# A change to a kernel

A Trainium2 kernel in raw Bass. Each change is traced through the code before it is run; then its result is given, and at the end why.

## The inputs

From the reference program:

~~~python
D_MODEL = 1024
BATCH = 1
SEQ = 256
DEPTH = 2
HEAD_DIM = 64
MEM_LEN = 256
MEM_HEADS = 4
MEM_WIDTH = MEM_HEADS * HEAD_DIM
MIX_WIDTH = D_MODEL
CONV_CH = MIX_WIDTH - MEM_WIDTH
CONV_WIDTH = 31
SWA_Q_HEADS = 12
SWA_KV_HEADS = 4
SWA_GROUP = SWA_Q_HEADS // SWA_KV_HEADS
SWA_Q_WIDTH = SWA_Q_HEADS * HEAD_DIM
SWA_KV_WIDTH = SWA_KV_HEADS * HEAD_DIM
WINDOW = 128
BLOCK = 128
D_FF_DENSE = 2816
N_EXPERTS = 8
TOP_K = 2
D_FF_EXPERT = 3584
N_EVEN = (DEPTH + 1) // 2
N_ODD = DEPTH // 2
RMS_EPS = 1e-6
LN_EPS = 1e-5
ALIBI_MAX_BIAS = 8.0
NEG_INF = -1e30
ROT_DIM = HEAD_DIM // 4
ROPE_THETA = 500000.0
DIL_GROUPS = ((128, 1), (512, 4), (2048, 16))
HEADS_PER_DIL_GROUP = 2
N_HEADS_A = len(DIL_GROUPS) * HEADS_PER_DIL_GROUP
N_HEADS_B = 6
N_HEADS_M = 4
MOBA_BLOCK = 256
MOBA_TOPK = 3
MOBA_Q_CHUNK = 32
N_MEM = 256
D_FF = 4 * D_MODEL
N_BRANCH = 3
WIDTH_A = N_HEADS_A * HEAD_DIM
WIDTH_A_OUT = HEADS_PER_DIL_GROUP * HEAD_DIM
WIDTH_B = N_HEADS_B * HEAD_DIM
def setup_inputs(seed=0):
    out = dict(first_inputs(seed))
    for name, value in second_inputs(seed + 1).items():
        if name != "x":
            out[name + "_2"] = value
    return out
def setup_inputs(seed=0):
    import zlib
    import numpy as np
    out = dict(_drawn_inputs(seed))
    spreads = {}
    factors = {'mem_norm_g': 4.192,
     'mem_k_norm_g': 8.0,
     'cv_memq_norm_g': 8.0,
     'sw_q_norm_g': 3.449,
     'sw_k_norm_g': 3.804,
     'sw_memq_norm_g': 8.0,
     'norm_mix_2': 3.961,
     'norm_mem_2': 8.0}
    for name, (base, spread) in spreads.items():
        noise = np.random.default_rng([zlib.crc32(name.encode()), seed]).standard_normal(out[name].shape)
        drawn = base * np.exp(spread * noise) if base else spread * noise
        out[name] = jnp.asarray(drawn.astype(out[name].dtype))
    for name, factor in factors.items():
        out[name] = (out[name] * factor).astype(out[name].dtype)
    return out
~~~

## The kernel

This version passes the check below. Parts that the changes do not touch are left out, as marked.

~~~python
import numpy as np
import concourse.bass as bass
from concourse import mybir
from contextlib import ExitStack
F32, F32R, I32 = mybir.dt.float32, mybir.dt.float32r, mybir.dt.int32
ACT, ALU, AX = mybir.ActivationFunctionType, mybir.AluOpType, mybir.AxisListType
P = 128
T = 2
S = T * P
D = 1024
KD = D // P
HD = 64
# ... lines 13 to 19 left out
NE, FFE = 8, 3584
KE = FFE // P
# ... lines 22 to 64 left out
SLOTS_MEM = [(6, 1), (8, 1)]
SLOTS_SWA = [(0, 1), (2, 1), (4, 1), (6, 1), (8, 1), (0, 1), (2, 1), (4, 1)]
# ... lines 67 to 75 left out
def build(nc, d):
    ctx = ExitStack()
    with ctx:
# ... lines 79 to 106 left out
        chi = sb("chi", [P, KD, S], F32R, region + 45056)
        clo = sb("clo", [P, KD, S], F32R, region + 53248)
# ... lines 109 to 114 left out
        hn = sb("hn", [P, T, D], F32)
# ... lines 116 to 140 left out
        def score_tile(slot):
            if slot < TILES_SMX:
                return SMX[:, slot]
            return hn[:, :, :].rearrange("p t n -> p (t n)")[:, (slot - 6) * 512:(slot - 5) * 512].rearrange(
# ... lines 145 to 206 left out
        A, B = Signals("a_"), Signals("b_")
# ... lines 208 to 257 left out
        s_y2 = sem("s_y2")
# ... lines 259 to 316 left out
        def _(e):
# ... lines 318 to 345 left out
            def expert_panel(expert, panel, slot, split):
                e.wait_ge(A.lo, split)
                e.dma_start(deep[:, slot, :], d["wm"][bass.ds(expert * PANELS_M + panel, 1)].rearrange("a p n -> p (a n)")
# ... lines 349 to 363 left out
            panels(B, lambda i: d["w2"][i], SLOTS)
            with e.Fori(0, 2 * PANELS_B // SLOTS - 1) as k:
                for i in range(SLOTS):
                    e.wait_ge(B.lo, k * SLOTS + (SLOTS + i + 1))
                    e.dma_start(raw[:, i, :], d["w2"][bass.ds(k * SLOTS + (SLOTS + i), 1)].rearrange("a p n -> p (a n)")
# ... lines 369 to 371 left out
            for t in range(T):
                e.wait_ge(B.nhn, t + 1)
                e.dma_start(hout[:, t, :], hn[:, t, :]).then_inc(s_out, 16)
# ... lines 375 to 419 left out
        def _(e):
# ... lines 421 to 432 left out
            def chunk(w, np_, last):
                w.n["p"] += np_
                split_to(w, min(w.n["p"] + LOOK, last))
                w.n["g"] += 1
# ... lines 437 to 487 left out
            def attention(w, pairs, slots, out=output_bank, between=lambda s: None):
# ... lines 489 to 516 left out
                def pair_out(i):
                    e.wait_ge(w.s.oturn, w.at("o", 1))
                    act(chi[:, pairs[i][3], :], out(w, w.n["o"])[:, S:2 * S], ACT.Copy).then_inc(w.s.ohi, 1)
# ... lines 520 to 547 left out
            act(hn[:, 1, :], h[:, 1, :], ACT.Copy, scale=norm_cols(w, 1)[:, 1:2]).then_inc(s_xr, 1)
# ... lines 549 to 568 left out
            chunk(w, 4, last)
# ... lines 570 to 594 left out
            chunk(w, 4, last)
# ... lines 596 to 601 left out
            for c in range(3):
                e.wait_ge(s_lsc, c + 1)
                for k in (2 * c, 2 * c + 1):
                    act(chi[:, k, :], cacc[:, k, :], ACT.Silu, scale=sp("lng", k, 1), bias=sp("lnb", k, 1))
# ... lines 606 to 617 left out
            for c in range(FF1 // 256):
                chunk(w, 4, last)
# ... lines 620 to 626 left out
            chunk(w, FF1 // 256, last)
            turned_early(w, lambda k: sp("swn", k, 1))
            chunk(w, FF1 // 256, last)
            turned_late(w, lambda k: sp("swn", k, 1))
            squares(w, h, (s_h, 4))
            for c in range(3):
                chunk(w, 4, last)
# ... lines 634 to 639 left out
            chunk(w, 4, last)
            turned_early(w, lambda k: sp("swf", k, 1))
            chunk(w, 4, last)
# ... lines 643 to 650 left out
            act(stat[:, 128:144], stat[:, 128:144], ACT.Exp).then_inc(s_ra, 1)
            e.wait_ge(s_tab, 1)
            turns = e.value_load(tab[0:1, 0:1], min_val=1, max_val=2)
            def gathered_hi(q):
                for k in (2 * q, 2 * q + 1):
                    i = act(xhi[:, k, 0:P], SC[k // 4][:, (k % 4) * P:(k % 4 + 1) * P], ACT.Copy, scale=sp("swf", k, 1))
                i.then_inc(s_xhi, 1)
            def hidden_hi(c):
                e.wait_ge(w.s.tdone, w.at("t", 1))
                bank = TB[w.n["t"] % 2][:, :].rearrange("p (a s) -> p a s", s=P)
                act(mhi[:, 2 * c:2 * c + 4, :], bank, ACT.Copy).then_inc(w.s.thi, 1)
                w.n["t"] += 1
            last = 1 << 30
            e.wait_ge(s_gat, 1)
            for q in range(4):
                gathered_hi(q)
            w.ring = (deep, s_deep, PANELS_A)
            split_to(w, w.n["p"] + LOOK)
            with e.Fori(0, turns) as it:
                w.loop(it, PER_TURN)
                for x in range(TURN):
                    for c in range(FFE // 256):
                        chunk(w, 4, last)
                        complete(w)
                        g = w.n["g"] - 1
                        e.wait_ge(s_act, it * (TURN * 14) + (x * 14 + FF1 // 256 + max(c - 1, 0)))
                        act(sg[:, c % 2, 0:256], L[2 * (g % 2)][:, 0:256], ACT.Silu).then_inc(s_silu, 1)
                        if c >= 2 and c % 2 == 0:
                            hidden_hi(c - 2)
                        if c == 3:
                            e.wait_ge(w.s.tdone, w.at("t", 1))
                            act(selT[:, :, 0:HD], TB[w.n["t"] % 2][:, 0:S].rearrange("p (t s) -> p t s", t=T)[:, :, 0:HD],
                                ACT.Copy).then_inc(w.s.thi, 1)
                            w.n["t"] += 1
                    split_to(w, w.n["p"] + 6)
                    hidden_hi(FFE // 256 - 2)
                    split_to(w, w.n["p"] + GATHER_AT + SLOTS)
                    e.wait_ge(s_gat, it * TURN + (x + 2))
                    for q in range(4):
                        gathered_hi(q)
                        split_to(w, w.n["p"] + GATHER_AT + SLOTS + q + 1)
                    for c in range(2):
                        chunk(w, KE // 2, last)
                        complete(w)
                        g = w.n["g"] - 1
                        act(outhi[:, c, :], L[2 * (g % 2)][:, :], ACT.Copy).then_inc(s_oh, 1)
                w.end("pgt")
            w.after(turns)
            w = Walk(e, B, B.va)
            for l in range(2):
                w.layer(l)
                last = 2 * PANELS_B
                split_to(w, LOOK)
                e.wait_ge(s_par, l + 1)
                turned(w, lambda k: n2[:, k:k + 1], chi)
                e.wait_ge(s_h, turns * (2 * TURN) + 8)
                turned_early(w, lambda k: n2[:, 8 + k:9 + k])
                chunk(w, 4, last)
                turned_late(w, lambda k: n2[:, 8 + k:9 + k])
                squares(w, h, (s_res, l * 4 + 0 + 4))
                for c in range(11):
                    chunk(w, 4, last)
                    if c >= 5:
                        complete(w)
                        g = w.n["g"] - 1
                        e.wait_ge(w.s.free, w.at("g", 1))
                        for t in range(T):
                            i = act(gates[:, t, (c - 5) * 512:(c - 4) * 512], L[2 * (g % 2) + t][:, :], ACT.Sigmoid,
                                    scale=norm_cols(w, 1)[:, t:t + 1])
                        i.then_inc(w.s.free, 1)
                head_rows(w, [(mkT[:, :, :], 2, 1.0)] + [(qkT[:, a[0]:a[-1] + 1, :], len(a), 0.125 if kind == "q" else 1.0)
                                                for a, kind in GROUPS2])
# ... lines 723 to 729 stand in the diff
                turned_late(w, None)
                chunk(w, 4, last)
                turned_early(w, lambda k: n2[:, 16 + k:17 + k], x2hi)
                chunk(w, 4, last)
                turned_late(w, lambda k: n2[:, 16 + k:17 + k], x2hi)
                squares(w, h, (s_res, l * 4 + 2 + 4))
                for c in range(8):
                    chunk(w, 4, last)
                    complete(w)
                    if c == 0:
                        e.wait_ge(w.s.nss, w.n["n"])
                    g = w.n["g"] - 1
                    for b in range(2):
                        n = 2 * c + b
                        if n >= 2:
                            e.wait_ge(s_l2, l * 16 + n - 1)
                        act(sg[:, b, :], L[2 * (g % 2) + b][:, :], ACT.Relu).then_inc(s_r2, 1)
                    for b in range(2):
                        n = 2 * c + b
                        e.wait_ge(s_q2, l * 16 + n + 1)
                        act(fhi[:, 4 * c + 2 * b:4 * c + 2 * b + 2, :],
                            sg[:, b, :].rearrange("p (a s) -> p a s", s=S), ACT.Copy).then_inc(s_h2, 1)
                for c in range(2):
                    chunk(w, 16, last)
            e.wait_ge(s_res, 11)
            for t in range(T):
                act(junk[:, t, 0:512], h[:, t, 0:512], ACT.Square, accum_out=stat[:, 16 + 4 * t:17 + 4 * t])
            for t in range(T):
                e.wait_ge(s_row, t + 1)
                act(junk[:, t, 512:D], h[:, t, 512:D], ACT.Square, accum_out=stat[:, 17 + 4 * t:18 + 4 * t]
                    ).then_inc(s_sq, 1)
        @block.vector
        def _(e):
            v = nc.vector
            def split_to(w, target):
                while w.split < target:
                    p = w.split
                    w.split += 1
                    q = p + 1
                    slots, loaded, first = w.ring
                    e.wait_ge(w.s.hi, q if w.it is None else w.it * w.per["p"] + q)
                    v.tensor_tensor(wlo[:, p % SLOTS, :], slots[:, (p - first) % len(loaded), :], whi[:, p % SLOTS, :].bitcast(F32),
                                    ALU.subtract).then_inc(w.s.lo, 1)
            def chunk(w, np_, last):
                w.n["p"] += np_
                split_to(w, min(w.n["p"] + LOOK, last))
                e.wait_ge(w.s.used, w.at("p", SLOTS))
                e.wait_ge(w.s.free, w.at("g", 2))
                w.n["g"] += 1
                return L[2 * ((w.n["g"] - 1) % 2)], L[2 * ((w.n["g"] - 1) % 2) + 1]
            def settled(w, np_):
                w.n["p"] += np_
                e.wait_ge(w.s.used, w.at("p", SLOTS))
                e.wait_ge(w.s.free, w.at("g", 2))
                w.n["g"] += 1
                return L[2 * ((w.n["g"] - 1) % 2)], L[2 * ((w.n["g"] - 1) % 2) + 1]
            def mean_square(w):
                e.wait_ge(w.s.nss, w.at("n", 1))
                v.tensor_scalar(norm_cols(w), norm_cols(w), 1.0 / D, EPS, ALU.mult, ALU.add).then_inc(w.s.nms, 1)
                w.n["n"] += 1
            def scaled_rows(w, dst, src):
                mean_square(w)
                e.wait_ge(w.s.nr, w.n["n"])
                for t in range(T):
                    i = v.tensor_scalar(dst[:, t, :], src[:, t, :], norm_cols(w, 1)[:, t:t + 1], None, ALU.mult)
                i.then_inc(w.s.nhn, 1)
            def norm_rows(w, src, gain):
                scaled_rows(w, hn, src)
                turned(w, gain)
            def turned(w, gain, out=None):
                for q in range(4):
                    turned_group(w, q, gain, out)
# ... lines 802 to 820 left out
            def head_norm(w, sq, rows, c, n):
                head_sums(w, sq, c, n)
                head_scale(w, rows, c, n, w.n["h"] - 1)
# ... lines 824 to 832 left out
            def head_scale(w, rows, c, n, norm_index):
                e.wait_ge(w.s.hr, norm_index + 1)
                for t in range(T):
                    x = rows[:, t, :].rearrange("p (a k) -> p a k", k=HD)
# ... lines 837 to 852 left out
            def attention(w, pairs, slots, out=output_bank, scored=None, between=None):
# ... lines 854 to 890 left out
                def scaled(i):
# ... lines 892 to 897 left out
                    rows = [P, T, 2, HD]
                    v.tensor_tensor(att[:, w.n["u"] % 2, :].rearrange("p (t x k) -> p t x k", t=T, x=2),
                                    out(w, w.n["u"])[:, 0:S].rearrange("p (t x k) -> p t x k", t=T, x=2),
                                    den.rearrange("p (x t) -> p t x", t=T).unsqueeze(3).to_broadcast(rows), ALU.mult
                                    ).then_inc(w.s.scaled, 1)
                    w.n["u"] += 1
                def pair_out(i):
                    tile = pairs[i][4]
                    e.wait_ge(w.s.ohi, w.at("o", 1))
                    v.tensor_tensor(clo[:, tile, :], out(w, w.n["o"])[:, S:2 * S], chi[:, tile, :].bitcast(F32), ALU.subtract
# ... lines 908 to 931 left out
            def add_rows(w, banks, n, done):
                for t in range(T):
                    x = h[:, t, n * 512:(n + 1) * 512]
                    i = v.tensor_tensor(x, banks[t][:, :], x, ALU.add)
# ... lines 936 to 954 left out
            v.tensor_scalar(hn[:, 0, :], h[:, 0, :], norm_cols(w, 1)[:, 0:1], None, ALU.mult).then_inc(s_xr, 1)
# ... lines 956 to 984 left out
            def tapped_chunk(n):
# ... lines 986 to 990 left out
                return chunk(w, 4, last)
            def glu(c, banks):
                e.wait_ge(s_sig, c + 1)
                for f in range(2):
                    i = v.scalar_tensor_tensor(u[:, 2 * c + f, PAD:PAD + S], banks[0][:, f * S:(f + 1) * S],
# ... lines 996 to 1011 left out
            banks = settled(w, 2)
            for t in range(T):
                w.link(v.tensor_copy(z[:, t, 0:256], banks[t][:, 0:256]))
# ... lines 1015 to 1022 left out
            banks = settled(w, 4)
            e.wait_ge(w.s.nr, 2)
            for t in range(T):
                i = v.tensor_scalar(mkv[:, t, :], banks[t][:, :], norm_cols(w, 1)[:, t:t + 1], None, ALU.mult)
# ... lines 1027 to 1060 left out
            for c in range(3):
                e.wait_ge(s_lhi, c + 1)
                v.tensor_tensor(clo[:, 2 * c:2 * c + 2, :], cacc[:, 2 * c:2 * c + 2, :],
                                chi[:, 2 * c:2 * c + 2, :].bitcast(F32), ALU.subtract).then_inc(s_llo, 1)
            attention(w, memory, SLOTS_MEM, lone_output, None, lambda s: split_to(w, w.n["p"] + 4 + s))
            banks = settled(w, 6)
            add_rows(w, banks, 0, s_h)
# ... lines 1068 to 1082 left out
            for c in range(FF1 // 256):
                banks = chunk(w, 4, last)
# ... lines 1085 to 1088 left out
                v.tensor_tensor(pair(x), pair(banks[0][:, :]), per_token, ALU.mult).then_inc(s_gr, 1)
                w.link(v.tensor_tensor(pair(y), pair(banks[1][:, :]), per_token, ALU.mult))
# ... lines 1091 to 1098 left out
            add_rows(w, chunk(w, FF1 // 256, last), 0, s_h)
            turned_early(w, lambda k: sp("swn", k, 1))
            add_rows(w, chunk(w, FF1 // 256, last), 1, s_h)
# ... lines 1102 to 1106 left out
            for c in range(3):
                banks = chunk(w, 4, last)
                e.wait_ge(w.s.nr, w.n["n"])
                for t in range(T):
                    i = v.tensor_scalar(z[:, t, c * 512:(c + 1) * 512], banks[t][:, :], norm_cols(w, 1)[:, t:t + 1], None,
# ... lines 1112 to 1127 left out
            add_rows(w, chunk(w, 4, last), 0, s_h)
            turned_early(w, lambda k: sp("swf", k, 1))
            add_rows(w, chunk(w, 4, last), 1, s_h)
# ... lines 1131 to 1145 left out
            R = scratch
# ... lines 1147 to 1183 left out
            before = R[:, 384:448].rearrange("p (a b) -> p a b", b=NE)
            w.link(v.tensor_tensor(before, nj.unsqueeze(1).to_broadcast([P, NE, NE]), low, ALU.mult))
            w.link(v.reduce_sum(first, before, axis=AX.X))
# ... lines 1187 to 1247 left out
            with e.Fori(0, turns) as it:
                w.loop(it, PER_TURN)
                for x in range(TURN):
                    for c in range(FFE // 256):
                        banks = chunk(w, 4, last)
                        e.wait_ge(s_silu, it * (TURN * 14) + (x * 14 + FF1 // 256 + c + 1))
                        y = sg[:, c % 2, 0:256]
                        v.tensor_tensor(hn[:, c // 2 % 2, c % 2 * 256:c % 2 * 256 + 256], y, banks[0][:, 256:512], ALU.mult).then_inc(s_act, 1)
# ... lines 1256 to 1267 left out
                            w.link(v.tensor_copy(jobcur[:, 1, :], jobgate[:, :, bass.ds(it * TURN + x, 1)].rearrange("p t a -> p (t a)")))
                            select(jobpos[:, :, bass.ds(it * TURN + (x + 1), 1)].rearrange("p t a -> p (t a)"))
                    split_to(w, w.n["p"] + 6)
                    hidden_lo(FFE // 256 - 2)
                    split_to(w, w.n["p"] + GATHER_AT + SLOTS)
                    for q in range(4):
                        split_to(w, w.n["p"] + GATHER_AT + SLOTS + q + 1)
                        e.wait_ge(s_xhi, it * (TURN * 4) + (x * 4 + 6 + q // 2 * 2))
                        gathered_lo(q)
                    for c in range(2):
                        banks = chunk(w, KE // 2, last)
                        e.wait_ge(s_oh, it * (TURN * 2) + (x * 2 + c + 1))
                        v.tensor_tensor(outlo[:, c, :], banks[0][:, :], outhi[:, c, :].bitcast(F32), ALU.subtract
                                        ).then_inc(s_ol, 1)
                        e.wait_ge(s_ol, it * (TURN * 2) + (x * 2 + c + 3))
                        e.sem_inc(w.s.free)
                w.end(("p", "g", "t", "vd"))
            w.after(turns)
            for c in range(2):
                add_scattered(c, turns, 0)
            e.drain().then_inc(B.lo, SLOTS)
            e.drain().then_inc(B.free, 2)
            e.drain().then_inc(B.tfree, 2)
            e.drain().then_inc(B.sfree, 4)
            e.drain().then_inc(B.ofree, 2)
            e.drain().then_inc(s_res, 4)
            w = Walk(e, B, B.vd)
            for l in range(2):
                w.layer(l)
                last = 2 * PANELS_B
                v.tensor_copy(n2[:, :], small[:, bass.ds(l * 24 + SM["norms2"][0], 24)]).then_inc(s_par, 1)
                e.wait_ge(s_par, l + 1)
                split_to(w, LOOK)
                turned(w, lambda k: n2[:, k:k + 1], (chi, clo))
                turned_early(w, lambda k: n2[:, 8 + k:9 + k])
                banks = chunk(w, 4, last)
                for t in range(T):
                    w.link(v.tensor_copy(mkv[:, t, :], banks[t][:, :]))
                e.sem_inc(B.free)
                e.sem_inc(s_z2)
                turned_late(w, lambda k: n2[:, 8 + k:9 + k])
                mean_square(w)
                for c in range(11):
                    if c < 5:
                        banks = chunk(w, 4, last)
                        e.wait_ge(w.s.nr, w.n["n"])
                        for t in range(T):
                            i = v.tensor_scalar(z[:, t, c * 512:(c + 1) * 512], banks[t][:, :],
                                                norm_cols(w, 1)[:, t:t + 1], None, ALU.mult)
                        w.link(i)
                        e.sem_inc(B.free)
                        if c == 4:
                            for base in (0, 1152):
                                for t in range(T):
                                    x = z[:, t, base:base + 768].rearrange("p (a k) -> p a k", k=HD)[:, :, 0:16]
                                    a = scratch[:, 0:192].rearrange("p (a k) -> p a k", k=16)
                                    b = scratch[:, 192:384].rearrange("p (a k) -> p a k", k=16)
                                    cs = co("cosx", 16 * t, 16).unsqueeze(1).to_broadcast([P, 12, 16])
                                    s1 = co("sinx", 16 * t, 8).unsqueeze(1).to_broadcast([P, 12, 8])
                                    s2 = co("sinx", 16 * t + 8, 8).unsqueeze(1).to_broadcast([P, 12, 8])
                                    w.mark(v.tensor_tensor(a, x, cs, ALU.mult))
                                    w.mark(v.tensor_tensor(b[:, :, 0:8], x[:, :, 8:16], s1, ALU.mult))
                                    w.link(v.tensor_tensor(b[:, :, 8:16], x[:, :, 0:8], s2, ALU.mult))
                                    w.link(v.tensor_tensor(x, a, b, ALU.add))
                            e.sem_inc(B.zrdy)
                    else:
                        w.n["p"] += 4
                        split_to(w, min(w.n["p"] + LOOK, last))
                        w.n["g"] += 1
                head_rows(w, [(mkT[:, :, :], 2, 1.0)] + [(qkT[:, a[0]:a[-1] + 1, :], len(a), 0.125 if kind == "q" else 1.0)
                                                for a, kind in GROUPS2])
                near, causal, dense = [BIG, BIG], [masked("causal")], [plain]
                attention(w, [(causal, True, near, False, 1), (causal, True, near, False, 2),
# ... lines 1341 to 1349 stand in the diff
                            if br == 0:
                                i = v.tensor_tensor(y, gt_, banks[t][:, :], ALU.mult)
                            else:
                                w.link(v.tensor_tensor(gt_, gt_, banks[t][:, :], ALU.mult))
                                i = v.tensor_tensor(y, y, gt_, ALU.add)
                        w.link(i)
# ... lines 1356 to 1362 stand in the diff
                add_rows(w, chunk(w, 4, last), 0, s_res)
                turned_early(w, lambda k: n2[:, 16 + k:17 + k], (x2hi, x2lo))
                add_rows(w, chunk(w, 4, last), 1, s_res)
                turned_late(w, lambda k: n2[:, 16 + k:17 + k], (x2hi, x2lo))
                mean_square(w)
                for c in range(8):
                    banks = chunk(w, 4, last)
                    for b in range(2):
                        n = 2 * c + b
                        e.wait_ge(s_r2, l * 16 + n + 1)
                        if b == 1:
                            e.sem_inc(B.free)
                        x = sg[:, b, :]
                        v.tensor_tensor(x, x, x, ALU.mult).then_inc(s_q2, 1)
                    for b in range(2):
                        n = 2 * c + b
                        e.wait_ge(s_h2, l * 16 + n + 1)
                        k = 4 * c + 2 * b
                        v.tensor_tensor(flo[:, k:k + 2, :], sg[:, b, :].rearrange("p (a s) -> p a s", s=S),
                                        fhi[:, k:k + 2, :].bitcast(F32), ALU.subtract).then_inc(s_l2, 1)
                for c in range(2):
                    if l == 1 and c == 1:
                        break
                    banks = chunk(w, 16, last)
                    if c == 0:
                        e.wait_ge(w.s.nr, w.n["n"])
                        w.link(v.tensor_tensor(norm_cols(w, 1), norm_cols(w, 1), norm_cols(w, 1), ALU.mult))
                    for t in range(T):
                        x = h[:, t, c * 512:(c + 1) * 512]
                        i = v.scalar_tensor_tensor(x, banks[t][:, :], norm_cols(w, 1)[:, t:t + 1], x, ALU.mult, ALU.add)
                    w.need(w.mark(i))
                    e.sem_inc(w.s.free)
                    e.sem_inc(s_res)
            split_to(w, last)
            w.n["p"] += 16
            up = norm_cols(w, 1)
            e.wait_ge(w.s.free, w.at("g", 2))
            e.wait_ge(s_gf, 16)
            for t in range(T):
                if t == 0:
                    e.wait_ge(s_half, 1)
                else:
                    e.wait_ge(w.s.used, w.at("p", SLOTS))
                x = h[:, t, 512:D]
                v.scalar_tensor_tensor(x, L[2 * (w.n["g"] % 2) + t][:, :], up[:, t:t + 1], x, ALU.mult, ALU.add
                                       ).then_inc(s_row, 1)
                sums = stat[:, 16 + 4 * t:18 + 4 * t]
                mean = stat[:, 18 + 4 * t:19 + 4 * t]
                e.wait_ge(s_sq, t + 1)
                w.link(v.tensor_tensor(mean, sums[:, 0:1], sums[:, 1:2], ALU.add))
                v.tensor_scalar(mean, mean, 1.0 / D, EPS, ALU.mult, ALU.add).then_inc(s_var, 1)
                e.wait_ge(s_r, t + 1)
                v.scalar_tensor_tensor(hn[:, t, :], h[:, t, :], mean, mbuf[:, 0, :], ALU.mult, ALU.mult
                                       ).then_inc(B.nhn, 1)
        @block.tensor
        def _(e):
            mm, tr = nc.tensor.matmul, nc.tensor.transpose
            def chunk_tokens(w, lhi, llo, panels, ntok=T, width=512, k0=0, before=None, pitch=512):
                e.wait_ge(w.s.free, w.at("g", 1))
                g, k, n = w.n["g"], k0, sum(panels)
                for step, tiles in enumerate(panels):
                    if before is not None:
                        before(step)
                    e.wait_ge(w.s.lo, w.at("p", 1 + SLOTS))
                    slot = w.n["p"] % SLOTS
                    for kk in range(tiles):
                        cols = slice(kk * pitch, kk * pitch + width)
                        for t in range(ntok):
                            row = slice(t * P, (t + 1) * P)
                            for q, (x, y) in enumerate(((lhi, whi), (lhi, wlo), (llo, whi))):
                                i = mm(L[2 * (g % 2) + t][:, 0:width], x[:, k, row], y[:, slot, cols],
                                       start=(k == k0 and q == 0), stop=(k == k0 + n - 1 and q == 2))
                        k += 1
                    i.then_inc(w.s.used, 1)
                    w.n["p"] += 1
                w.n["g"] += 1
            def chunk_rows(w, lhi, llo, n, done):
                e.wait_ge(w.s.free, w.at("g", 1))
                g, first = w.n["g"], n - SLOTS
                def panel(step, t):
# ... lines 1443 to 1449 left out
                for step in range(first):
                    e.wait_ge(w.s.lo, w.at("p", 1 + SLOTS))
                    panel(step, 0)
                    panel(step, 1).then_inc(w.s.used, 1)
                    w.n["p"] += 1
                for t in range(T):
                    for step in range(first, n):
                        e.wait_ge(w.s.lo, w.at("p", 1 + SLOTS))
                        i = panel(step, t)
# ... lines 1459 to 1465 left out
            def chunk_features(w, before=None, hi=xhi, lo=xlo):
                e.wait_ge(w.s.free, w.at("g", 1))
                g = w.n["g"]
                for j in range(4):
                    if before is not None:
                        before(j)
# ... lines 1472 to 1493 left out
            def turn_group(w, src, q):
                turn(w, [(kk * S + t * P, src[:, t, (2 * q + kk) * P:(2 * q + kk + 1) * P])
                         for kk in range(2) for t in range(T)])
            def turn_rows(w, src, ready):
                e.wait_ge(*ready)
                for q in range(3):
                    turn_group(w, src, q)
                def before(panel):
                    if panel == 1:
                        turn_group(w, src, 3)
                    e.wait_ge(w.s.tfree, w.at("t", max(panel - 1, 0)))
                return before
            def early(w, src, ready):
                def before(panel):
                    if panel in (2, 3):
                        e.wait_ge(*ready)
                        turn_group(w, src, panel - 2)
                return before
            def late(w, src, ready):
                def before(panel):
                    if panel == 0:
                        e.wait_ge(w.s.tfree, w.at("t", 2))
                    if panel == 1:
                        e.wait_ge(*ready)
                        for q in range(2, 4):
                            turn_group(w, src, q)
                    if panel >= 2:
                        e.wait_ge(w.s.tfree, w.at("t", panel - 1))
                return before
# ... lines 1523 to 1624 left out
            chunk_features(w, before=turn_rows(w, hn, (s_xr, 2)))
# ... lines 1626 to 1628 left out
            chunk_tokens(w, xhi, xlo, [4, 4], width=256, pitch=256)
            chunk_tokens(w, xhi, xlo, FULL, before=turn_rows(w, mbuf, (s_in[3], 16)))
# ... lines 1631 to 1660 left out
            def out_panel(c, j):
                e.wait_ge(w.s.lo, w.at("p", 1 + SLOTS))
                slot = w.n["p"] % SLOTS
                for kk in range(2):
                    k = 2 * j + kk
                    for t in range(T):
                        row = slice(t * P, (t + 1) * P)
                        for q, (x, y) in enumerate(((chi, whi), (chi, wlo), (clo, whi))):
# ... lines 1669 to 1683 left out
            placed = attention(w, memory, SLOTS_MEM, lone_output, None, out_panels)
            placed(1)
# ... lines 1686 to 1688 left out
            for q in range(2):
                turn_group(w, h, q)
            out_panel(1, 3)
            w.n["g"] += 2
            rows = late(w, h, (s_h, 2))
            def spread(panel):
                if panel == 0:
# ... lines 1696 to 1699 left out
            for c in range(FF1 // 256):
                chunk_features(w, before=(rows, spread)[c] if c < 2 else None)
            chunk_tokens(w, fhi, flo, [2] * (FF1 // 256), before=lambda i: e.wait_ge(s_frdy, i + 1))
            chunk_tokens(w, fhi, flo, [2] * (FF1 // 256), before=early(w, h, (s_h, 3)))
            rows = late(w, h, (s_h, 4))
            for c in range(3):
                chunk_tokens(w, xhi, xlo, FULL, before=rows if c == 0 else None)
# ... lines 1707 to 1714 left out
            placed = attention(w, [window_pair(p) for p in range(6)] + mem_pairs(8), SLOTS_SWA)
            chunk_tokens(w, chi, clo, FULL, before=lambda i: placed(2 * i + 1))
            chunk_tokens(w, chi, clo, FULL, before=early(w, h, (s_h, 5)))
# ... lines 1718 to 1720 left out
            for q in range(2, 4):
                turn_group(w, h, q)
# ... lines 1723 to 1753 left out
                for t in range(T):
                    for q, y in enumerate((outhi, outlo)):
                        i = mm(SC[t][:, :], selT[:, t, :], y[:, c, :], start=(q == 0), stop=(q == 1))
                i.then_inc(s_scat, 1)
            e.wait_ge(s_tokl, 1)
            gather(1)
            warm(9, idle)
            with e.Fori(0, turns) as it:
                w.loop(it, PER_TURN)
                for x in range(TURN):
                    e.wait_ge(s_xj, it * TURN + (x + 1))
                    def turn_hidden(c):
                        e.wait_ge(s_act, it * (TURN * 14) + (x * 14 + FF1 // 256 + c + 1))
                        turn(w, [(kk * P, hn[:, c // 2 % 2, kk * P:(kk + 1) * P]) for kk in range(4)])
                    for c in range(FFE // 256):
                        chunk_tokens(w, xhi, xlo, FULL, ntok=1)
                        if c >= 2 and c % 2 == 0:
                            turn_hidden(c - 1)
                        if c == 3:
                            turn(w, [(t * P, sel[:, t, :].bitcast(F32)) for t in range(T)])
                        if c == 1:
                            e.wait_ge(s_ol, it * (TURN * 2) + (x * 2 + 2))
                            scatter(0)
                        if c == 2:
                            e.wait_ge(s_h, it * (TURN * 2) + (x * 2 + 7))
                            scatter(1)
                    def hidden_ready(i):
                        if i == 0:
                            e.wait_ge(w.s.tfree, w.at("t", 1))
                        if i == 3:
                            turn_hidden(FFE // 256 - 1)
                        if i == GATHER_AT:
                            e.wait_ge(s_h, it * (TURN * 2) + (x * 2 + 8))
                            gather(it * TURN + (x + 2))
                        if i == 10:
                            e.wait_ge(w.s.tfree, w.at("t", 1))
                        if i == 12:
                            e.wait_ge(w.s.tfree, w.at("t", 2))
                    chunk_tokens(w, mhi, mlo, [2] * (KE // 2), ntok=1, before=hidden_ready)
                    chunk_tokens(w, mhi, mlo, [2] * (KE // 2), ntok=1)
                w.end("pgt")
            e.wait_ge(s_ol, turns * (2 * TURN) + 2)
            e.wait_ge(s_xj, turns * TURN + 1)
            scatter(0)
            e.wait_ge(s_h, turns * (2 * TURN) + 7)
            scatter(1)
            e.wait_ge(s_res, 4)
            e.drain().then_inc(B.used, SLOTS)
            e.drain().then_inc(B.rcopy, 2)
            e.drain().then_inc(B.pv, 2)
            w = Walk(e, B)
            for l in range(2):
                w.layer(l)
                e.wait_ge(s_par, l + 1)
                rows, ahead = turn_rows(w, mbuf, (A.nhn, 1)), early(w, h, (s_res, l * 4 + 3 + (l == 0)))
                def entry(panel):
                    rows(panel)
                    if panel == 3:
                        e.wait_ge(w.s.tfree, w.at("t", 1))
                    ahead(panel)
                chunk_tokens(w, chi, clo, FULL, before=entry)
                rows = late(w, h, (s_res, l * 4 + 4))
                for c in range(11):
                    chunk_tokens(w, xhi, xlo, FULL, before=rows if c == 0 else None)
                e.wait_ge(B.zrdy, l + 1)
                e.wait_ge(s_z2, l + 1)
                turn_heads(w, [[(c * S + t * P, mkv[:, t, c * P:(c + 1) * P]) for c in range(2) for t in range(T)]]
                           + [[(c * S + t * P, z[:, t, PAIRS2[a]:PAIRS2[a] + P]) for c, a in enumerate(pairs)
                               for t in range(T)] for pairs, _ in GROUPS2])
                e.wait_ge(B.hact, (l + 1) * 5)
                e.wait_ge(B.hdve, (l + 1) * 5)
                def parted(q, vcol):
                    return (q, qkT[:, q + 3, :], lambda x, kt: z[:, kt, vcol + x * HD:vcol + (x + 1) * HD])
# ... lines 1827 to 1842 stand in the diff
                for c in range(8):
                    chunk_features(w, before=rows if c == 0 else None, hi=x2hi, lo=x2lo)
                ready = lambda i: e.wait_ge(s_l2, l * 16 + (i + 1))
                chunk_tokens(w, fhi, flo, [2] * 16, before=ready)
                if l == 0:
                    chunk_tokens(w, fhi, flo, [2] * 16, before=ready)
                else:
                    chunk_rows(w, fhi, flo, 16, s_half)
def chunks_of(w, width=512):
    k, n = w.shape
    kp, nc_ = -(-k // 256), -(-n // 512)
    out = np.zeros((nc_, kp, P, 2, 512), w.dtype)
    for c in range(nc_):
        cols = w[:, c * 512:(c + 1) * 512]
        for i in range(k // P):
            out[c, i // 2, :, i % 2, 0:cols.shape[1]] = cols[i * P:(i + 1) * P]
    return out.reshape(nc_ * kp, P, 1024)
def narrow(w):
    return w.reshape(2, 4, P, 256).transpose(0, 2, 1, 3).reshape(2, P, 1024)
def paired(a, b):
    k, n = a.shape
    both = np.stack([x.reshape(k // 256, 2, P, n // 256, 256).transpose(3, 0, 2, 1, 4) for x in (a, b)], axis=4)
    return both.reshape(n // 256 * (k // 256), P, 1024)
def tiles(v):
    return v.reshape(-1, P).T
def constants():
    i = np.arange(P)
    tok = np.arange(S)
    dist = (tok[:, None] - tok[None, :]).astype(np.float32)
    rows = lambda m: m.reshape(T, P, S).transpose(1, 0, 2).reshape(P, T * S)
    blocked = lambda ok: rows(np.where(ok, np.float32(0), np.float32(-1e30)))
    causal = dist >= 0
    e8 = np.arange(NE)
    inv = (1.0 / (np.float32(500000.0) ** (np.arange(0, 16, 2, dtype=np.float32) / np.float32(16)))).astype(np.float32)
    ang = tok.astype(np.float32)[:, None] * inv[None, :]
    cos, sin = np.cos(ang).astype(np.float32), np.sin(ang).astype(np.float32)
    per = lambda m: m.reshape(T, P, 16).transpose(1, 0, 2).reshape(P, T * 16)
    wide = lambda v: np.broadcast_to(v.reshape(1, -1), (P, v.size))
    c = dict(
        ident=np.eye(P), tri=(i[:, None] < i[None, :]), ones=np.ones((P, P)), iota=wide(i),
        slope=wide(-np.exp2(-8.0 * (np.arange(12) + 1.0) / 12)),
        low=wide((e8[None, :] < e8[:, None]).astype(np.float32)),
        dist=rows(np.where(causal & (dist < 128), dist, np.float32(1e33))),
        win=blocked(causal & (dist <= 128)), dil4=blocked(causal & (dist % 4 == 0)),
        dil16=blocked(causal & (dist % 16 == 0)), causal=blocked(causal),
        cosx=per(np.concatenate([cos, cos], 1)), sinx=per(np.concatenate([-sin, sin], 1)))
    return np.ascontiguousarray(np.concatenate([np.asarray(c[k], np.float32).reshape(P, n) for k, n in CONST.items()], 1))
def kernel(**a):
    import concourse.bacc as bacc
    from concourse.bass_utils import run_bass_kernel_spmd as run
    a = {k: np.asarray(v) for k, v in a.items()}
    two = lambda g: np.concatenate([g, g]).reshape(P, 1)
    cv, sw = a["cv_w_in"][0], a["sw_w_in"][0]
    order = [x + 3 * y + 6 * g for g in range(2) for x in range(3) for y in range(2)]
    sw = np.concatenate([sw[:, i * HD:(i + 1) * HD] for i in order] + [sw[:, 768:]], 1)
    w1 = np.concatenate([
        paired(cv[:, 0:CONV], cv[:, CONV:2 * CONV]), narrow(cv[:, 2 * CONV:]), chunks_of(a["w_mem_kv"]),
        chunks_of(a["cv_w_out"][0])[[0, 1, 2, 4, 5, 3, 6, 7]], paired(a["cv_w_gate"][0], a["cv_w_up"][0]), chunks_of(a["cv_w_down"][0]),
        chunks_of(sw), chunks_of(np.concatenate([a["sw_w_out"][0][h * HD:(h + 1) * HD] for p in SWA_PAIRS for h in p]
                                                + [a["sw_w_out"][0][768:]]))])
    wm = np.concatenate([x for e in range(NE) for x in (
        paired(a["sw_we_gate"][0, e], a["sw_we_up"][0, e]), chunks_of(a["sw_we_down"][0, e]))])
    w2 = []
# ... lines 1906 to 1913 stand in the diff
        mem_g=tiles(a["mem_norm_g"]), cvn=tiles(a["cv_attn_norm_g"][0]), cvf=tiles(a["cv_ffn_norm_g"][0]),
        swn=tiles(a["sw_attn_norm_g"][0]), swf=tiles(a["sw_ffn_norm_g"][0]), bglu=tiles(a["cv_b_glu"][0]),
        dww=a["cv_dw_w"][0].reshape(TAPS, FC, P).transpose(2, 1, 0).reshape(P, FC * TAPS),
        dwb=tiles(a["cv_dw_b"][0]), lng=tiles(a["cv_ln_g"][0]), lnb=tiles(a["cv_ln_b"][0]),
        memk=two(a["mem_k_norm_g"]), cvq=two(a["cv_memq_norm_g"][0]), swmq=two(a["sw_memq_norm_g"][0]),
        swq=two(a["sw_q_norm_g"][0]), swk=two(a["sw_k_norm_g"][0]),
        sinks=np.broadcast_to(a["sw_sinks"][0].reshape(1, 12), (P, 12)),
        router=a["sw_router"][0].reshape(KD, P, NE).transpose(1, 0, 2).reshape(P, KD * NE),
        norms2=np.concatenate([tiles(a[k][l]) for l in range(2) for k in ("norm_mem_2", "norm_mix_2", "norm_mlp_2")], 1))
    small = np.concatenate([parts[k] for k in SMALL], 1)
    arrays = dict(x=a["x"][0], mem=a["mem"][0], mem2=a["mem_2"][0], w1=w1, wm=wm, w2=w2, small=small,
                  const=constants(), gfin=np.broadcast_to(a["norm_final_2"].reshape(1, D), (P, D)))
    arrays = {k: np.ascontiguousarray(v) for k, v in arrays.items()}
    nc = bacc.Bacc("TRN2", target_bir_lowering=False, num_devices=1)
    d = {k: nc.dram_tensor(k, v.shape, mybir.dt.from_np(v.dtype), kind="ExternalInput").ap() for k, v in arrays.items()}
    d["out"] = nc.dram_tensor("out", (S, D), F32, kind="ExternalOutput").ap()
    build(nc, d)
    r = run(nc, [arrays], core_ids=[0])
    return r.results[0]["out"].reshape(1, S, D)
~~~

## The check

Each version is built for the chip and then run in the instruction-level simulator with its race detector on. The run must end, and the outputs must be finite and agree with the reference within bounds. A version can fail by a data race, a semaphore race, a deadlock, NaN or inf, wrong values, a read of memory that it has not written, or a refusal by the build. The simulator fills memory that was never written with NaN and refuses most reads of bytes that still belong to an earlier tile.

## Change 1, to the kernel above

~~~diff
--- before.py
+++ after.py
@@ -723,7 +723,7 @@
                 attention(w, [(1, True, None, 1), (1, True, None, 2), (3, True, None, 0), (1, True, None, 3),
                               (1, False, None, 4), (1, False, None, 5)], SLOTS_HYB)
                 for c in range(5):
-                    chunk(w, [1, 2, 1][c % 3], last)
+                    chunk(w, (1, 1, 2, 2, 1)[c], last)
                 for q in range(2):
                     turned_group(w, q, None)
                 chunk(w, 1, last)
@@ -1341,9 +1341,9 @@
                               ([masked("win"), masked("dil4"), masked("dil16")], True, near, False, 0),
                               (causal, True, near, False, 3), (dense, False, near, False, 4),
                               (dense, False, near, False, 5)], SLOTS_HYB)
-                for n in range(2):
-                    for br in range(3):
-                        banks = chunk(w, [1, 2, 1][br], last)
+                for br in range(3):
+                    for n in range(2):
+                        banks = chunk(w, (1, 2, 1)[br], last)
                         for t in range(T):
                             gt_ = gates[:, t, br * D + n * 512:br * D + (n + 1) * 512]
                             y = hn[:, t, n * 512:(n + 1) * 512]
@@ -1356,7 +1356,7 @@
                         e.sem_inc(B.free)
                         if br == 2:
                             e.sem_inc(s_y2)
-                        if n == 1 and br == 1:
+                        if br == 2 and n == 0:
                             for q in range(2):
                                 turned_group(w, q, None)
                 turned_late(w, None)
@@ -1827,16 +1827,16 @@
                 dilated = ([parted(g, 768 + 2 * g * HD) for g in range(3)], True)
                 blocks = [([parted(6 + i, 1920 + 2 * i * HD)], True) for i in range(3)]
                 placed = attention(w, [blocks[0], blocks[1], dilated, blocks[2]] + mem_pairs(12), SLOTS_HYB)
+                placed(2)
                 for n in range(2):
-                    placed(2)
                     chunk_tokens(w, chi, clo, [1], k0=0)
-                    placed(5)
+                placed(3)
+                for n in range(2):
                     chunk_tokens(w, chi, clo, [2, 1], k0=1)
-                    if n == 1:
-                        e.wait_ge(s_y2, 2 * l + 1)
-                        for q in range(2):
-                            turn_group(w, hn, q)
-                    chunk_tokens(w, chi, clo, [2], k0=4)
+                placed(5)
+                chunk_tokens(w, chi, clo, [2], k0=4)
+                rows = early(w, hn, (s_y2, 2 * l + 1))
+                chunk_tokens(w, chi, clo, [2], k0=4, before=lambda panel: (rows(2), rows(3)))
                 chunk_tokens(w, xhi, xlo, FULL, before=late(w, hn, (s_y2, 2 * l + 2)))
                 chunk_tokens(w, xhi, xlo, FULL, before=early(w, h, (s_res, l * 4 + 5)))
                 rows = late(w, h, (s_res, l * 4 + 6))
@@ -1906,8 +1906,7 @@
     for l in range(2):
         pa, pb, pm = (chunks_of(a[f"w_proj_{b}_2"][l]) for b in "abm")
         w2 += [chunks_of(a["w_mem_kv_2"][l]), chunks_of(a["w_in_2"][l])]
-        for n in range(2):
-            w2 += [pa[n:n + 1], pb[2 * n:2 * n + 2], pm[n:n + 1]]
+        w2 += [pa, pb, pm]
         w2 += [chunks_of(a["w_out_2"][l]), chunks_of(a["w_up_2"][l]), chunks_of(a["w_down_2"][l])]
     w2 = np.concatenate(w2)
     parts = dict(
~~~

### Trace

1. The diff, hunk by hunk.
 - ACT branch-projection chunks: panel counts for the first five go from `[1, 2, 1][c % 3]` (1,2,1,1,2) to `(1, 1, 2, 2, 1)`. The sixth stays 1. Touches `w.n["p"]`, splits.
 - Vector: the loops swap to branch outer, half inner. Touches L banks, `gates`, `hn`, `B.free`.
 - Vector: `turned_group` 0 and 1 now follow `br == 2 and n == 0`. Touches TB and `xlo`.
 - TensorE: two `[1]` chunks, `placed(3)`, two `[2, 1]` chunks, `placed(5)`, two `[2]` chunks. The turning of `hn` moves into the last chunk's `before`. Touches L, TB, `s_y2`, `chi`, `clo`.
 - Host: `w2` holds `pa, pb, pm` whole.

2. Do the panels match? `pa` has K=128, so one panel per half. `pb` has K=384, so two panels per half, with 2 and 1 tiles. `pm` has K=256, so one panel per half. `chunks_of` puts halves outermost, so DRAM holds a0 a1 b00 b01 b10 b11 m0 m1: 8 panels, as before. PE consumes 1,1,2,2,1,1 panels. Vector takes `(1, 2, 1)[br]` twice each: 1,1,2,2,1,1. ACT takes 1,1,2,2,1, then 1. All three end at the same `w.n["p"]` and `w.n["g"]`, six chunks on. The order closes.

3. Do the sums in `hn` hold? Branch 0 writes y for both halves. Branch 1 multiplies its gate slice and adds into y, and so does branch 2. Column slices for n=0 (0:512) and n=1 (512:1024) are disjoint, and the slice `br * D + n * 512` is unchanged. Each branch ends with `w.link(i)`, ahead of the next read of y. The values close.

4. Does `s_y2` still mean a finished half? The first increment of a layer comes at br=2, n=0, giving 2l+1 with columns 0:512 complete. The second, at br=2, n=1, gives 2l+2. PE waits 2l+1 and turns groups 0 and 1 (columns 0:512), then waits 2l+2 in `late` for groups 2 and 3. For l=0 the waits are 1 and 2, for l=1 they are 3 and 4. Closed.

5. Could the turning inside the last chunk deadlock? The chunk first waits `w.s.free` at g+1, which after the initial two credits asks for chunk index 3 to be drained. Vector drains 3, then 4 (br=2, n=0), and raises `s_y2`. PE has already issued chunk 4. ACT issues its two turned groups after the fifth chunk, and Vector does too. `rows(2)` and `rows(3)` run while `chunk_tokens` builds, before `rows` is rebound. TB order is groups 0,1, then 2,3 in `late`, as before. No cycle appears.

6. Are the needed attention tiles ready? Vector's pair list gives tiles 1, 2, 0, 3, 4, 5 for pair indices 0 to 5. Tile 0 is index 2, covered by `placed(2)`. Tiles 1, 2, 3 are indices 0, 1, 3, covered by `placed(3)`. Tiles 4, 5 are covered by `placed(5)`. As operands, `chi` and `clo` are ready.

7. Are the destination banks free as well? A chunk writes `L[2 * (g % 2) + t]` whole, 512 columns, two banks. Let the first branch chunk have index g. Before: chunk g ran after `placed(2)`, then `placed(5)` stood before chunk g+1. After: chunks g and g+1 both run after `placed(2)`, so the second pair of L banks is written before pairs 3, 4 and 5 are known to be evacuated. The other wait, `w.s.free` at g+2 in value, needs only chunk g-1 drained, which happened in the gate chunks. `w.s.lo` for this chunk's panel covers the weights and Vector's earlier work, but not the attention's reads: `split_to` with `LOOK` splits that panel before the attention.

8. Who else uses L? The Trainium skill's PSUM page gives 8 banks of 2 KiB. The indices in print name L 0..3, TB 0..1 and SC 0..1, which is all eight. An attention output takes a full bank: `out(...)[:, 0:S]` and `out(...)[:, S:2 * S]`, 2 × 256 fp32. `ofree` starts with 2 credits, so two such banks alternate. Scores and probability transposes need SC and TB at least. The body of `output_bank` is left out, but its two banks fit only in an idle L pair.

9. Test that against the passing callers. In the window attention the first FULL chunk starts at `placed(1)` while pairs 2..7 are pending, so outputs are not in that chunk's own pair. The second chunk starts only after `placed(7)`. The memory attention interleaves `out_panel` for two output chunks, filling both L pairs, and there it takes `lone_output` instead. The old hybrid code gave `placed(5)` before its second chunk although tiles 1..3 need only index 3. All three agree with outputs living in the pair opposite the next chunk, which is chunk g+1's pair.

10. Follow the new timing. PE has issued its attention, then chunk g: one tile, two token blocks, three products, six matmuls. Chunk g+1 then issues `start=True` matmuls into the opposite pair. For pairs 4 and 5, ACT may still be at `act(chi[:, pairs[i][3], :], out(...)[:, S:2 * S], ACT.Copy)` and Vector at the `clo` subtraction from that bank. Nothing between PE's `placed(2)` and chunk g+1 waits on those reads; `placed(3)` comes later and covers only index 3. The PSUM page states that a TensorE write and another engine's access to one bank and quadrant at once raise a collision, and the engines run unsynchronised. Stale or overwritten outputs could follow too, but the unordered access is met first.

11. Weighing: panel order, sums, `s_y2`, turning and operand readiness all close. The open place is the second `[1]` chunk under `placed(2)` alone, overwriting L banks that the later pairs' outputs most likely occupy. The exact body of `output_bank` is unseen, which leaves some room for a pass. The forecast is a PSUM data race between PE's chunk g+1 and ACT's or Vector's reading of the attention output.

Verdict before the run: it fails with a data race (chance of passing: 23 in 100).

### Result

The version failed with a data race.

~~~text
PsumBankConflict: PSUM bank conflict (core 0): PE WRITE(L2) and the earlier DVE READ(L2) both use PSUM bank 2, partitions 0-31, and nothing orders them: the earlier instruction is DVE instruction #1792 and engine PE is only synchronized with DVE instructions through #1791.
Prior Instruction I-19952 : DVE TensorTensor wait:S[b_ohi]>=5 out=[dt.float32r@clo_68_set+1024:[[2048, 128], [1, 256]]] in=[dt.float32@L2_set+256:[[512, 128], [1, 256]], dt.float32@chi_67_set+1024:[[2048, 128], [1, 256]]] op=AluOpType.subtract  update:S[b_ofree]++1
Current Instruction I-32356 :  PE Matmult wait:S[b_lo]>=54 out=[dt.float32@L2_set:[[512, 128], [1, 512]]] in=[dt.float32r@whi_52_set+1024:[[4096, 128], [1, 512]], dt.float32r@chi_67_set:[[2048, 128], [1, 128]]] start_tensor_calc=True stop_tensor_calc=False tile_size=(128, 128) tile_position=(0, 0) 
~~~

## Trying a fix

Steps 7 and 10 found this fault. PE's write to `L2`, with `b_lo` >= 54 and `whi` offset 1024, is panel 49 and chunk 13, the second `[1]`. DVE #1792 subtracts tile 4 (`clo` offset 1024) from `L2`. `placed(5)` must stand before chunk 13; `placed(3)` is too late and too low.

~~~diff
--- before.py
+++ after.py
@@ -1831,8 +1831,7 @@
                 for n in range(2):
                     chunk_tokens(w, chi, clo, [1], k0=0)
-                placed(3)
+                    placed(5)
                 for n in range(2):
                     chunk_tokens(w, chi, clo, [2, 1], k0=1)
-                placed(5)
                 chunk_tokens(w, chi, clo, [2], k0=4)
                 rows = early(w, hn, (s_y2, 2 * l + 1))
~~~

Chunk 12 still needs only tile 0 and writes `L0` and `L1`; chunk 13 now follows all six evacuations. Both the old and the patched code wait on `placed(5)` after one branch panel, and all attention work precedes the branch chunks' work on ACT and DVE, so no new cycle is expected. Repeating the call matches the old loop. The turning still comes after seven branch panels. What remains is a hidden fault in the left-out turning or split helpers, which seems unlikely. Chance of passing: 88 in 100.

The patched version passed the check.

The run confirms that `placed(5)` ahead of the second `[1]` chunk orders the `L2` accesses in the simulator; the patched version was not run on a chip. The patch cures the fault and keeps the branch-outer order. It gives up issuing that chunk and the `[2, 1]` chunks before the last pairs are placed. The loop's second `placed(5)` has nothing further to wait for, and no other place needs mending. The try's "must" says more than the message does: the message requires only that pair 4's read come before chunk 13, and the need to wait for pair 5 is not shown. The body of `placed` is left out as well, so that it waits for the outputs to be read is inferred from its callers and agrees with the pass.

## Why change 1 failed

The rule is the Trainium skill's PSUM page: two engines on one bank and quadrant must be ordered. The `free` wait counts drained matmul chunks, not attention outputs. Before the change, `placed(5)` stood ahead of the second projection chunk. By that page a chip raises a collision when the accesses overlap, and the read goes wrong; an early overwrite would also spoil `clo`.

The trace in hindsight. The forecast was right. Steps 7 and 10 decided it, and the message confirms pair 4. Step 7 overstates one point: it counts pair 3 among the pairs not known to be evacuated, but the message has PE synchronized with DVE through #1791, the instruction just before pair 4's subtraction, and pair 3's subtraction is earlier still. Step 9 counts pairs 2..7 as pending at `placed(1)` in the same way, and no printed line shows that. Steps 8 and 9 rested on left-out lines: the body of `output_bank` and the bank use of scores were inferred from the count of eight banks and from other callers. The result settles that one late pair's output lies in the opposite L pair; for pair 5 that remains unshown. The patched version keeps the panel order, the `hn` sums and the `s_y2` turning that steps 2 to 5 closed, which supports those closings in the simulator.

To carry over. When chunks that alternate between PSUM bank pairs are reordered around attention waits, compute each chunk's bank from its running index and check that the waits before it cover every earlier access by another engine, read or write, to the quadrants of that bank which the chunk writes, beyond the operands it needs.
